# A change to a kernel

A Trainium2 kernel in raw Bass. Each change is traced through the code before it is run; then its result is given, and at the end why.

## The inputs

From the reference program:

~~~python
D_MODEL = 1024
BATCH = 1
SEQ = 256
DEPTH = 1
DEC_BATCH = 1
DEC_SEQ = 1024
PAST_LEN = 128
D_MIX = D_MODEL
POOL_WIDTH = D_MIX // 2
POOL_WINDOWS = (2, 4, 8, 16)
POOL_GROUP = POOL_WIDTH // len(POOL_WINDOWS)
MLSTM_WIDTH = D_MIX - POOL_WIDTH
MLSTM_HEADS = 4
MLSTM_HEAD_DIM = MLSTM_WIDTH // MLSTM_HEADS
CHUNK = 128
N_GATE_COLS = 4 * MLSTM_HEADS
OFF_POOL = 0
OFF_Q = OFF_POOL + POOL_WIDTH
OFF_K = OFF_Q + MLSTM_WIDTH
OFF_V = OFF_K + MLSTM_WIDTH
OFF_O = OFF_V + MLSTM_WIDTH
OFF_G = OFF_O + MLSTM_WIDTH
P_IN = OFF_G + N_GATE_COLS
N_GROUPS = 4
EXPERTS_PER_GROUP = 8
N_EXPERTS = N_GROUPS * EXPERTS_PER_GROUP
TOP_K_INNER = 2
D_EXPERT = D_MODEL // 2
MOE_BLOCK = 128
EPS = 1e-6
kernel_name = "hymba_pool_mlstm_hmoe_encoder"
_drawn_inputs = setup_inputs
def setup_inputs(seed: int = 0) -> dict:
    key = jax.random.key(seed)
    ks = jax.random.split(key, 20)
    f32 = jnp.float32
    nrm = lambda k, shape, s: jax.random.normal(k, shape, f32) * s
    H = MLSTM_HEADS
    i_bias = nrm(ks[6], (DEPTH, 2 * H), 0.1)
    f_bias = jnp.tile(jnp.linspace(3.0, 6.0, H, dtype=f32), 2)[None, :] + nrm(ks[7], (DEPTH, 2 * H), 0.1)
    return {
        "x_prompt": nrm(ks[0], (BATCH, SEQ, D_MODEL), 1.0),
        "x_sample": nrm(ks[1], (DEC_BATCH, DEC_SEQ, D_MODEL), 1.0),
        "norm1_g": 1.0 + nrm(ks[2], (DEPTH, D_MODEL), 0.05),
        "w_in": nrm(ks[3], (DEPTH, D_MODEL, P_IN), D_MODEL ** -0.5),
        "pool_w": nrm(ks[4], (DEPTH, len(POOL_WINDOWS), POOL_GROUP, POOL_GROUP), POOL_GROUP ** -0.5),
        "pool_scale": 1.0 + nrm(ks[5], (DEPTH, POOL_WIDTH), 0.1),
        "gate_b": jnp.concatenate([i_bias, f_bias], axis=-1),
        "head_norm_g": 1.0 + nrm(ks[8], (DEPTH, MLSTM_WIDTH), 0.05),
        "w_out": nrm(ks[9], (DEPTH, D_MIX, D_MODEL), D_MIX ** -0.5),
        "norm2_g": 1.0 + nrm(ks[10], (DEPTH, D_MODEL), 0.05),
        "router_group_w": nrm(ks[11], (DEPTH, D_MODEL, N_GROUPS), D_MODEL ** -0.5),
        "router_group_b": nrm(ks[12], (DEPTH, N_GROUPS), 0.01),
        "router_expert_w": nrm(ks[13], (DEPTH, D_MODEL, N_GROUPS, EXPERTS_PER_GROUP), D_MODEL ** -0.5),
        "router_expert_b": nrm(ks[14], (DEPTH, N_GROUPS, EXPERTS_PER_GROUP), 0.01),
        "expert_w_gate": nrm(ks[15], (DEPTH, N_EXPERTS, D_MODEL, D_EXPERT), D_MODEL ** -0.5),
        "expert_w_up": nrm(ks[16], (DEPTH, N_EXPERTS, D_MODEL, D_EXPERT), D_MODEL ** -0.5),
        "expert_w_down": nrm(ks[17], (DEPTH, N_EXPERTS, D_EXPERT, D_MODEL), D_EXPERT ** -0.5),
        "final_norm_g": 1.0 + nrm(ks[18], (D_MODEL,), 0.05),
    }
def setup_inputs(seed=0):
    import zlib
    import numpy as np
    out = dict(_drawn_inputs(seed))
    spreads = {}
    factors = {'router_group_b': 3.399, 'router_expert_b': 3.554}
    for name, (base, spread) in spreads.items():
        noise = np.random.default_rng([zlib.crc32(name.encode()), seed]).standard_normal(out[name].shape)
        drawn = base * np.exp(spread * noise) if base else spread * noise
        out[name] = __import__('jax').numpy.asarray(drawn.astype(out[name].dtype))
    for name, factor in factors.items():
        out[name] = (out[name] * factor).astype(out[name].dtype)
    return out
~~~

## The kernel

This version passes the check below. Parts that the changes do not touch are left out, as marked.

~~~python
from contextlib import ExitStack
import numpy as np
import concourse.bass as bass
from concourse import mybir
F32 = mybir.dt.float32
F32R = mybir.dt.float32r
BF16 = mybir.dt.bfloat16
I32 = mybir.dt.int32
ALU = mybir.AluOpType
ACT = mybir.ActivationFunctionType
AX = mybir.AxisListType
P = 128
KB = 1024
EPS = 1e-6
MASKED = -1e30
def build(nc, x_prompt, x_sample, norm1_g, w_in, pool_w, pool_scale, gate_b, head_norm_g, w_out,
          norm2_g, router_group_w, router_group_b, router_expert_w, router_expert_b,
          expert_w_gate, expert_w_up, expert_w_down, final_norm_g, y_prompt, y_sample):
    S0, D = x_prompt.shape[1:]
    S1 = x_sample.shape[1]
    T = S0 + S1
    NT = T // P
    C0 = S0 // P
    KD = D // P
    NG = pool_w.shape[1]
    WINDOWS = (2, 4, 8, 16)
    H = head_norm_g.shape[1] // P
    PW, MW = NG * P, H * P
    GR = router_group_w.shape[2]
    EPG = router_expert_w.shape[3]
    E = GR * EPG
    F = expert_w_gate.shape[3]
    KF = F // P
    NL = GR + E
    CAP = T
# ... lines 36 to 41 stand in the diff
    ogate_dram = nc.dram_tensor("ogateT", (MW, T), F32).ap()
    rows_dram = nc.dram_tensor("gate_rows", (NT, H // 2, 4, 2, P), F32).ap()
    units_dram = nc.dram_tensor("mlstm_units", (NT, H // 2, P, 5, 2, P), F32).ap()
# ... lines 45 to 48 left out
    def at(name, off, shape, dt):
        return nc.alloc_sbuf_tensor_at(name, shape, dt, offset=off)
    def const(name, shape, dt=F32):
        size = int(np.prod(shape[1:])) * (2 if dt == BF16 else 4)
        off = top[0]
        top[0] += (size + 31) // 32 * 32
        return at(name, off, shape, dt)
    ident = const("ident", [P, P])
# ... lines 57 to 70 left out
    rowval = const("rowval", [P, 2, NT], I32)
# ... lines 72 to 77 left out
    slot_i = const("slot_i", [P, NT, 2], I32)
    ROWS = top[0]
    inter_rows = const("inter_rows", [P, T])
    negm_rows = const("negm_rows", [P, T])
    mixf = at("mixf", ROWS, [P, 2, KD, P], F32)
    rt = at("rt", ROWS + 8 * KB, [P, 512], F32)
    sentinel = at("sentinel", ROWS, [80, E * CAP // 80], I32)
    mprev = const("mprev", [64, NT])
    mlast = const("mlast", [64, NT])
    rgs = const("rgs", [P, NT, GR])
# ... lines 88 to 94 stand in the diff
    xT_lo = at("xT_lo", X0 + 40 * KB, [P, KD, T], F32R)
    W0 = X0 + 80 * KB
    w_hi = at("w_hi", W0, [P, 4, KD, P], F32R)
    w_lo = at("w_lo", W0 + 16 * KB, [P, 4, KD, P], F32R)
    w_st = at("w_st", W0 + 32 * KB, [P, 2, KD, P], F32)
    Q0 = W0 + 40 * KB
# ... lines 101 to 111 left out
    g1_b = at("g1_b", A0 + 20 * KB, [P, D], F32)
# ... lines 113 to 117 left out
    END = V0 + 8 * KB
# ... lines 119 to 133 left out
    N_FAR = 4
# ... lines 135 to 143 left out
    def cbuf(name, shape, dt=F32):
# ... lines 145 to 151 left out
    x1 = at("x1", END - 4 * NT * D, [P, NT, D], F32)
    g2_b = at("g2_b", X0 + 72 * KB, [P, D], F32)
# ... lines 154 to 157 left out
    def mbuf(name, shape, dt=F32):
# ... lines 159 to 161 left out
    NST, NRG = 12, 6
    gx = mbuf("gx", [P, 2, D])
    yo = mbuf("yo", [P, 2, D])
    sg = mbuf("sg", [P, F])
    hh = mbuf("hh", [P, F])
    e_st = mbuf("e_st", [P, NST, 2, 512])
# ... lines 168 to 172 left out
    ht_lo = mbuf("ht_lo", [P, 2, KF, P], F32R)
    rows_to = mbuf("rows_to", [P, NT * E + 1], I32)
# ... lines 175 to 183 stand in the diff
    ctx = ExitStack()
    with ctx:
# ... lines 186 to 192 stand in the diff
        small_done, first_load = sem("small_done"), sem("first_load")
        pool_step, consts_done, bias_zero, edges_done, gate_slot_zero = (
            sem(n) for n in ("pool_step", "consts_done", "bias_zero", "edges_done", "gate_slot_zero"))
        sq_done, root_done, xn_done, xt_ready, xhi_done, xlo_done = (
            sem(n) for n in ("sq_done", "root_done", "xn_done", "xt_ready", "xhi_done", "xlo_done"))
        pads_zero, whi_done, wlo_done, proj_ready, act_took, gates_took, v_took = (
            sem(n) for n in ("pads_zero", "whi_done", "wlo_done", "proj_ready", "act_took", "gates_took", "v_took"))
        pooled, mixer_ready, ev_full = sem("pooled"), sem("mixer_ready"), sem("ev_full")
        g_abs, g_exp, g_ln, rows_ready, turned, dec_ready, cols_done, v_ones, inter_done, rows_out = (
            sem(n) for n in ("g_abs", "g_exp", "g_ln", "rows_ready", "turned", "dec_ready", "cols_done", "v_ones",
                             "inter_done", "rows_out"))
        blk_in = [sem(f"blk_in{i}") for i in range(5)]
        blk_out = [sem(f"blk_out{i}") for i in range(5)]
        masked, kq_ready, wgt_done, s_done = (sem(n) for n in ("masked", "kq_ready", "wgt_done", "s_done"))
        tile_in = [sem(f"tile_in{i}") for i in range(NT)]
        num_ready, kv_ready, rdn_done, state_done, h_done = (
            sem(n) for n in ("num_ready", "kv_ready", "rdn_done", "state_done", "h_done"))
# ... lines 210 to 216 stand in the diff
                             "mixhi_done", "mixlo_done"))
        out_ready, x1_done, x1root_done, xn2_done, x1T_ready, x1T_done, logits_ready, logits_taken = (
            sem(n) for n in ("out_ready", "x1_done", "x1root_done", "xn2_done", "x1T_ready", "x1T_done", "logits_ready",
                             "logits_taken"))
        xn2_out = [sem(f"xn2_out{i}") for i in range(2)]
        list_out = [sem(f"list_out{i}") for i in range(2)]
        chosen_done, rank_ready, slots_done, count_ready, rounds_done, wexp_done = (
            sem(n) for n in ("chosen_done", "rank_ready", "slots_done", "count_ready", "rounds_done", "wexp_done"))
        e_load = [sem(f"e_load{i}") for i in range(NST)]
        first_rows, later_rows = sem("first_rows"), sem("later_rows")
        gx_load = [sem(f"gx_load{i}") for i in range(2)]
        ehi_done, elo_done, piece_used, no_row, gx_zero, ext_ready, exhi_done, exlo_done = (
            sem(n) for n in ("ehi_done", "elo_done", "piece_used", "no_row", "gx_zero",
                             "ext_ready", "exhi_done", "exlo_done"))
        sg_done, h_ready, ht_ready, hthi_done, htlo_done, y_left, y_right, row_picked, row_placed = (
# ... lines 232 to 238 stand in the diff
        U, G, U_LAST, O, K, Q, VV = 0, NG - 1, NG, NG + 1, NG + 1 + H, NG + 1 + 2 * H, NG + 1 + 3 * H
# ... lines 240 to 291 left out
            return step not in (C0 - 1, NT - 1)
        def states_kept(n):
            return sum(carries(m // 2) for m in range(n))
        def unit_sem(n):
            return n if n < N_FAR else N_FAR + (n - N_FAR) % 4
        def unit_signals(n):
            return 32 if n < N_FAR else 16
        def units_signalled(i, upto=NU):
            return sum(unit_signals(n) for n in range(upto) if unit_sem(n) == i)
        def complete_after(t):
            return 2 * (C0 if t < C0 else max(t, NT - 1 + C0 - t) + 1)
        order = sorted(range(NT), key=complete_after)
# ... lines 304 to 325 left out
        def slot_loads(i, b):
            return 8 * i + 16 - 8 * b
# ... lines 328 to 332 left out
        def gu_piece(i, c):
            if isinstance(i, int) and i == 0:
                return c, c, c % NRG, 1
            return 12 * i - 4 + c, (8 + c) % NST, (2 + c) % NRG, i + c // 4
# ... lines 337 to 341 left out
        def _(sp):
            def slice_in(m):
# ... lines 344 to 353 left out
                c = COL[first] + (m - first) * P
# ... lines 355 to 361 stand in the diff
                (wpool[:, :, :], pool_w[0].rearrange("g c e -> c g e")),
# ... lines 363 to 366 left out
                (g2_cols[:, :], norm2_g[0].rearrange("(p k) -> p k", k=KD)),
                (rbias[:, 0:GR], router_group_b[0:1, :].broadcast_to([P, GR])),
                (rbias[:, GR:NL], router_expert_b[0:1].rearrange("a g e -> a (g e)").broadcast_to([P, E])),
            ):
                sp.dma_start(dst, src).then_inc(consts_in, 16)
# ... lines 372 to 387 left out
            def block_in(i):
# ... lines 389 to 399 left out
                rows = rows_dram[ck, pair, :, :, :]
                for tile, first, stop in stages[st]:
                    n = min(stop, 4) - first
                    sp.dma_start(tile[:, 0:n, :, :].rearrange("p j h n -> p (j h n)"),
                                 rows[first:first + n, :, :].rearrange("j h n -> (j h n)").unsqueeze(0)
                                 .broadcast_to([P, n * 2 * P])).then_inc(blk_in[st], 16)
# ... lines 406 to 412 left out
            def unit_load(n):
                step, d, ck = unit(n)
                if n >= N_FAR + 4:
                    sp.wait_ge(num_ready, n - 3)
                    wait(sp, kv_ready, states_kept(n - 3))
                arrived = tile_in[unit_sem(n)]
                first, stop = (WGT_B, KEY_B + 1) if d else (WGT_F, QI_F + 1)
                parts = 2 * (stop - first)
                src = units_dram[ck, :, :, first:stop, :, :].rearrange("b p j h n -> p b (j h) n")
                if n < N_FAR:
                    for pair in range(H // 2):
                        t = 2 * n + pair
                        sp.dma_start(first_units[:, 0:parts, t * P:(t + 1) * P], src[:, pair, :, :]).then_inc(arrived, 16)
                    return
                sp.dma_start(units[(n - N_FAR) % 4][:, :, 0:parts, :], src).then_inc(arrived, 16)
# ... lines 428 to 480 left out
                        mixer_in(i)
# ... lines 482 to 488 stand in the diff
                x_again(i)
            def piece_in(piece, src, d2):
                number, slot, _, _ = piece
                wait(sp, elo_done, number - NST + 1)
                dst = e_st[:, slot, :, :]
# ... lines 494 to 524 left out
            n_half = load_half_steps(sp)
            with sp.Fori(2, n_half) as j:
                step(2 * j)
                step(2 * j + 1)
# ... lines 529 to 542 stand in the diff
        def _(pool):
            def x_in_tile(t):
# ... lines 545 to 550 left out
            pool.memset(ident[:, :], 0.0).then_inc(pool_step, 1)
# ... lines 552 to 571 left out
            pool.iota(rowval[:, :, :], pattern=[[T, 2], [P, NT]], base=0, channel_multiplier=1).then_inc(consts_done, 1)
            pool.iota(sentinel[:, :], pattern=[[0, E * CAP // 80 // P], [1, P]], base=2 * T,
                      channel_multiplier=0).then_inc(pool_step, 1)
            pool.iota(ramp_i[:, 0:EPG], pattern=[[-1, EPG]], base=EPG, channel_multiplier=0).then_inc(pool_step, 1)
            pool.iota(ramp_i[:, EPG:EPG + E], pattern=[[1, E]], base=0, channel_multiplier=0).then_inc(pool_step, 1)
# ... lines 577 to 589 stand in the diff
                    logw = stage_part(stage_of(i), WGT_B if d else WGT_F)
                    ins = pool.affine_select(out=logw, in_=logw, compare_op=ALU.is_ge, fill=MASKED, base=0,
                                             pattern=[[0, 2], [sign, P]], channel_multiplier=-sign)
                ins.then_inc(masked, 1)
            def entries_out(i):
                pool.wait_ge(slots_done, i + 1)
                for k in range(2):
                    pool.indirect_dma_start(
                        out=list_dram, out_offset=bass.IndirectOffsetOnAxis(ap=slot_i[:, i, k:k + 1], axis=0),
                        in_=rowval[:, k, order[i]:order[i] + 1], in_offset=None).then_inc(list_out[i % 2], 16)
# ... lines 600 to 611 left out
            def rows_in(i, b):
                wait(pool, ext_ready, i - 1)
                if isinstance(i, int):
                    rows = rows_to[:, i:i + 1]
                else:
                    pool.tensor_copy(row_of[:, b:b + 1], rows_to[:, bass.ds(i, 1)]).then_inc(row_picked, 1)
                    pool.wait_ge(row_picked, i - 4)
                    pool.sem_inc(pool_past, 1)
                    rows = row_of[:, b:b + 1]
                pool.indirect_dma_start(
                    out=gx[:, b, :], out_offset=None, in_=xn2_dram,
                    in_offset=bass.IndirectOffsetOnAxis(ap=rows, axis=0),
                    bounds_check=2 * T - 1, oob_is_err=False).then_inc(gx_load[b], 16)
            def rows_out(i, b):
                pool.wait_ge(y_left, i + 1)
                pool.wait_ge(y_right, i + 1)
                pool.tensor_copy(row_to[:, b:b + 1], rows_to[:, bass.ds(i, 1)]).then_inc(row_placed, 1)
                pool.wait_ge(row_placed, i + 1)
                pool.sem_inc(pool_past, 1)
# ... lines 631 to 655 stand in the diff
                (a_hi, a_lo), (b_hi, b_lo) = a, b
                pe.matmul(out, a_hi, b_hi, start=start, stop=False)
# ... lines 658 to 661 left out
            def x_transposes(t):
# ... lines 663 to 665 left out
                for k in range(KD):
                    last = pe.transpose(psum[:, 4 + 2 * (t % 2) + k // 4, (k % 4) * P:(k % 4 + 1) * P],
# ... lines 668 to 673 left out
            def mix_pooled(g):
# ... lines 675 to 677 left out
                for s in range(len(SEGS)):
# ... lines 679 to 684 left out
                    for col, seq, m in parts:
                        first = pos[seq] + a + col - (S0 if seq else 0)
                        last = pe.matmul(out[:, col:col + m], wpool[:, g, :], u_ext[:, g, first:first + m],
# ... lines 688 to 706 left out
            for n, (kind, m, s) in enumerate(proj):
# ... lines 708 to 711 left out
                for k in range(KD):
                    last = product3(psum[:, n % 4, 0:length], (w_hi[:, m % 4, k, :], w_lo[:, m % 4, k, :]),
# ... lines 714 to 721 left out
                if kind == "o" and n + 1 < NPROJ and proj[n + 1][0] == "k":
                    pe.wait_ge(ev_full, place["a", NG - 1, 2] + 1)
                    pe.wait_ge(rows_ready, 1)
                    for c in range(NT):
                        for kind, row in enumerate((g_m, g_i, g_b)):
                            o = (c % 3) * 108 + kind * 36
                            last = pe.transpose(psum[:, 4 + c // 3, o:o + 36], row[0:36, c * P:(c + 1) * P],
                                                ident[0:36, 0:36])
                    last.then_inc(turned, 1)
                    for r in range(2 * H):
                        last = pe.matmul(psum[:, 7, 256 + r * NT:256 + (r + 1) * NT], one_row(32 * (r // H) + r % H), mlast[:, :],
                                         start=True, stop=True)
                    last.then_inc(dec_ready, 1)
            for t in range(NT):
# ... lines 736 to 741 left out
                for k in range(KD):
                    tok = slice(t * P, (t + 1) * P)
                    last = product3(psum[:, n % 4, :], (xT_hi[:, k, tok], xT_lo[:, k, tok]),
                                    (w_hi[:, :, k, :], w_lo[:, :, k, :]), k == 0, k == KD - 1)
                last.then_inc(proj_ready, 1)
            def unit_rows(n):
                step, d, ck = unit(n)
                pe.wait_ge(tile_in[unit_sem(n)], units_signalled(unit_sem(n), n + 1))
                if n >= 2:
                    pe.wait_ge(h_done, n - 1)
                    wait(pe, state_done, states_kept(n - 1))
                for h in range(H):
# ... lines 754 to 756 left out
                    last = pe.matmul(out, unit_part(n, h), v[:, ck, h, :], start=from_zero(step), stop=True)
                last.then_inc(num_ready, 1)
                for h in range(H):
                    keys = unit_part(n, 2 * H + h) if d else kT[:, h, ck * P:(ck + 1) * P]
                    if carries(step):
                        last = pe.matmul(psum[:, 4 * (n % 2) + 2 + h // 2, (h % 2) * (P + 1):(h % 2 + 1) * (P + 1)],
# ... lines 763 to 765 left out
            def h_transposes(i):
# ... lines 767 to 769 left out
                for k in range(H):
                    last = pe.transpose(psum[:, 4 if i else 2, k * P:(k + 1) * P],
# ... lines 772 to 850 left out
            def gate_up(i, b):
                pe.wait_ge(exlo_done, i + 1)
                wait(pe, h_ready, i)
                for c in range(8):
                    number, _, r, _ = gu_piece(i, c)
                    pe.wait_ge(elo_done, number + 1)
                    for kk in range(2):
                        k = 2 * (c // 2) + kk
                        last = product3(psum[:, c % 2, :], (ex_hi[:, b, k, :], ex_lo[:, b, k, :]),
                                        (e_hi[:, r, kk, :], e_lo[:, r, kk, :]), k == 0, k == KD - 1)
                    last.then_inc(piece_used, 1)
            def down(piece, i, b, turned=None):
# ... lines 863 to 865 left out
                for c in range(4):
                    number, _, r, _ = piece(c)
                    pe.wait_ge(elo_done, number + 1)
                    for half in range(2):
                        last = product3(psum[:, 4 + half, :], (ht_hi[:, b, c, :], ht_lo[:, b, c, :]),
                                        (e_hi[:, r, half, :], e_lo[:, r, half, :]), c == 0, c == 3)
                    last.then_inc(piece_used, 1)
                    if turned is not None and c == 1:
                        h_turn(turned)
            def h_turn(i):
                pe.wait_ge(h_ready, i + 1)
                for k in range(KF):
                    last = pe.transpose(psum[:, 6, k * P:(k + 1) * P], hh[:, k:F:KF], ident[:, :])
                last.then_inc(ht_ready, 1)
            def step(i, b):
                gate_up(i, b)
# ... lines 882 to 887 stand in the diff
            step(1, 1)
            step(2, 0)
            step(3, 1)
            n_half = load_half_steps(pe)
            with pe.Fori(2, n_half) as j:
# ... lines 893 to 897 left out
        def _(act):
            steps = [0]
            def link(ins):
                steps[0] += 1
                ins.then_inc(act_step, 1)
                act.wait_ge(act_step, steps[0])
# ... lines 904 to 1146 left out
            n_half = load_half_steps(act)
# ... lines 1148 to 1150 left out
            last_i = 2 * n_half - 1
            for c in range(4):
                hi_part(last_piece(last_i, c))
                if c == 0:
# ... lines 1155 to 1164 stand in the diff
        def _(dve):
            steps = [0]
            def link(ins):
                steps[0] += 1
                ins.then_inc(dve_step, 1)
                dve.wait_ge(dve_step, steps[0])
            def w_part(m):
                dve.wait_ge(whi_done, m + 1)
                dve.tensor_tensor(w_lo[:, m % 4, :, :], w_st[:, m % 2, :, :], w_hi[:, m % 4, :, :].bitcast(F32),
                                  ALU.subtract).then_inc(wlo_done, 1)
            def x_part(t):
                dve.wait_ge(xhi_done, t + 1)
                b = 4 + 2 * (t % 2)
                for half in range(2):
                    k = slice(4 * half, 4 * half + 4)
                    ins = dve.tensor_tensor(xT_lo[:, k, t * P:(t + 1) * P],
                                            psum[:, b + half, :].rearrange("p (k n) -> p k n", k=4),
                                            xT_hi[:, k, t * P:(t + 1) * P].bitcast(F32), ALU.subtract)
                ins.then_inc(xlo_done, 1)
            dve.memset(epsc[:, :], EPS)
            dve.memset(onec[:, :], 1.0).then_inc(small_done, 1)
# ... lines 1186 to 1192 stand in the diff
                if t >= 2:
                    dve.wait_ge(xt_ready, t - 1)
                dve.scalar_tensor_tensor(out=xn[:, t % 2, :], in0=x_in[:, t % 3, :], scalar=stat[:, 1, t:t + 1],
                                         in1=g1_b[:, :], op0=ALU.mult, op1=ALU.mult).then_inc(xn_done, 1)
# ... lines 1197 to 1260 left out
            def gate_rows_stabilised():
# ... lines 1262 to 1267 left out
                for a, b in ((0, S0), (S0, T)):
                    ins = dve.tensor_tensor_scan(g_m[:, a:b], g_b[:, a:b], g_e[:, a:b], 0.0, ALU.add, ALU.max)
                link(ins)
                m_end = ends(g_m)
# ... lines 1272 to 1278 stand in the diff
                                              op0=ALU.mult, op1=ALU.subtract))
                link(dve.tensor_tensor(chunked(g_f), chunked(g_e), per_chunk(mlast), ALU.subtract))
# ... lines 1281 to 1284 left out
                dve.tensor_tensor(mlast[:, :], mprev[:, :], mlast[:, :], ALU.subtract).then_inc(rows_ready, 1)
# ... lines 1286 to 1396 left out
            def residual(i):
# ... lines 1398 to 1400 left out
                x1_t = x1[:, t, :].rearrange("p (a n) -> p a n", a=2)
                dve.tensor_tensor(x1_t, x1_t, two(2 * b), ALU.add).then_inc(x1_done, 1)
            def second_norm(i):
                b, t = i % 2, order[i]
                dve.wait_ge(x1root_done, i + 1)
                link(dve.reciprocal(stat[:, 3, i:i + 1], stat[:, 3, i:i + 1]))
# ... lines 1407 to 1413 stand in the diff
            gtop, gr, etop, er, etop2 = (rt[:, 52 + i:53 + i] for i in range(5))
            eq, oh_g, oh_e = rt[:, 60:68], rt[:, 68:72], rt[:, 72:88]
            esel, esel2 = rt[:, 88:96], rt[:, 96:104]
            emask, both, prod, rank = rt[:, 128:160], rt[:, 160:224], rt[:, 224:288], rt[:, 288:320]
            slot_f = rt[:, 320:322]
# ... lines 1419 to 1465 left out
            for t in range(NT + 1):
# ... lines 1467 to 1478 left out
                if t + 4 < NT:
# ... lines 1480 to 1496 stand in the diff
                    k = slice(4 * half, 4 * half + 4)
                    ins = dve.tensor_tensor(ex_lo[:, b, k, :], psum[:, 2 + half, :].rearrange("p (k n) -> p k n", k=4),
                                            ex_hi[:, b, k, :].bitcast(F32), ALU.subtract)
                ins.then_inc(exlo_done, 1)
            def ht_lo_part(i, b):
                dve.wait_ge(hthi_done, i + 1)
                dve.tensor_tensor(ht_lo[:, b, :, :], psum[:, 6, :].rearrange("p (k n) -> p k n", k=KF),
                                  ht_hi[:, b, :, :].bitcast(F32), ALU.subtract).then_inc(htlo_done, 1)
            def y_half(i, b, whole):
# ... lines 1506 to 1515 stand in the diff
                if not split:
                    lo_part(gu_piece(i, 2))
                if not isinstance(i, int) or i >= 2:
                    y_half(i - 2, b, down_piece(i - 1, 3)[0] + 1)
                for c in range(max(split, 3), 8):
# ... lines 1521 to 1527 stand in the diff
                lo_part(gu_piece(0, c))
            dve.memset(rows_to[:, NT * E:NT * E + 1], 2 * T).then_inc(no_row, 1)
            for c in range(2, 6):
                if c == 5:
# ... lines 1532 to 1545 stand in the diff
            with dve.Fori(2, n_half) as j:
                step(2 * j, 0)
                step(2 * j + 1, 1)
            last_i = 2 * n_half - 1
            for c in range(4):
                lo_part(last_piece(last_i, c))
# ... lines 1552 to 1575 stand in the diff
def kernel(**inputs):
    import numpy as _np
# ... lines 1578 to 1591 left out
~~~

## The check

Each version is built for the chip and then run in the instruction-level simulator with its race detector on. The run must end, and the outputs must be finite and agree with the reference within bounds. A version can fail by a data race, a semaphore race, a deadlock, NaN or inf, wrong values, a read of memory that it has not written, or a refusal by the build. The simulator fills memory that was never written with NaN and refuses most reads of bytes that still belong to an earlier tile. The race detector takes semaphore waits and drains, with what follows from them, as order. Queue order serves between TensorE's matmuls and transposes, except in the row-tile case below; on another engine it does not order a compute instruction's write after an earlier compute instruction's read, whatever the distance. It also counts as data races, when nothing orders them, two engines on one PSUM bank and 32-partition quadrant, reads included; two matmuls from different row tiles of one tiling mode into one bank and quadrant; and two Pool instructions in which different Q7 cores both read or both write the same 16 partitions, the cores being counted from each operand's start partition. A wait on an engine's compute instruction covers its earlier compute instructions. Most reads of SBUF or PSUM bytes last written under another tensor's name are refused, padding included.

## Change 1, to the kernel above

~~~diff
--- before.py
+++ after.py
@@ -36,6 +36,7 @@
     SEGS = [(0, 512), (512, 512), (1024, 256)]
     assert (NT, KD, NG, H, KF, E) == (10, 8, 4, 4, 4, 32) and D == 1024
     xn2_dram = nc.dram_tensor("xn2_scratch", (2 * T, D), F32).ap()
+    w_dram = nc.dram_tensor("entry_weights", (2 * T, 1), F32).ap()
     y_dram = nc.dram_tensor("expert_rows", (2 * T + P, D), F32).ap()
     list_dram = nc.dram_tensor("row_lists", (CAP * E, 1), I32).ap()
     pooled_dram = nc.dram_tensor("pooledT", (PW, T), F32).ap()
@@ -88,7 +89,7 @@
     rd21 = const("rd21", [P, NT])
     wts = const("wts", [P, 4, NT])
     chosen = const("chosen", [P, NT, E], BF16)
-    half_steps = const("half_steps", [1, 4], I32)
+    half_steps = const("half_steps", [P, 4], I32)
     R0 = (top[0] + 63) // 64 * 64
     X0 = R0
     xT_hi = at("xT_hi", X0, [P, KD, T], F32R)
@@ -175,9 +176,14 @@
     row_of = mbuf("row_of", [P, 2], I32)
     row_to = mbuf("row_to", [P, 2], I32)
     assert m_off[0] <= END - 4 * NT * D
-    gf_b = at("gf_b", X0, [P, D], F32)
-    f_y = at("f_y", X0 + 4 * KB, [P, NT, 2, D], F32)
-    f_sq = at("f_sq", X0 + (4 + 8 * NT) * KB, [P, D], F32)
+    w_rows = at("w_rows", ROWS, [2 * NT, P], F32)
+    w_row = at("w_row", ROWS + KB, [P, 2], F32)
+    slot_e = at("slot_e", ROWS + KB + 64, [P, NT, 2], I32)
+    in_last = at("in_last", ROWS + KB + 192, [P, NT, 2], F32)
+    last_key = at("last_key", ROWS + KB + 320, [P, NT, 2], F32)
+    last_min = at("last_min", ROWS + KB + 448, [P, NT], F32)
+    rest_rows = at("rest_rows", ROWS + KB + 512, [P, NT, 2], I32)
+    last_rows = at("last_rows", ROWS + KB + 640, [P, NT], I32)
     psum = nc.alloc_psum_tensor("psum", [P, 8, 512], F32)
     def two(i):
         return psum[:, i:i + 2, :]
@@ -186,7 +192,7 @@
         ctx.enter_context(nc.allow_non_contiguous_dma(reason="one word to a partition"))
         def sem(name):
             return ctx.enter_context(nc.semaphore(name))
-        consts_in, g1_in, list_set, rw_done = sem("consts_in"), sem("g1_in"), sem("list_set"), sem("rw_done")
+        consts_in, norms_in, table_set, rw_done = sem("consts_in"), sem("norms_in"), sem("table_set"), sem("rw_done")
         x_load = [sem(f"x_load{i}") for i in range(3)]
         w_load = [sem(f"w_load{i}") for i in range(2)]
         ev_out = [sem(f"ev_out{i}") for i in range(4)]
@@ -210,7 +216,6 @@
         wo_load = [sem(f"wo_load{i}") for i in range(2)]
         wohi_done, wolo_done = sem("wohi_done"), sem("wolo_done")
         c_in = [sem(f"c_in{i}") for i in range(2)]
-        g2_in = sem("g2_in")
         xc_in = [sem(f"xc_in{i}") for i in range(2)]
         hsum_done, hss_done, hroot_done, hrecip_done, hn_done, hT_ready, mixf_done, mixhi_done, mixlo_done = (
             sem(n) for n in ("hsum_done", "hss_done", "hroot_done", "hrecip_done", "hn_done", "hT_ready", "mixf_done",
@@ -232,7 +237,9 @@
             sem(n) for n in ("sg_done", "h_ready", "ht_ready", "hthi_done", "htlo_done", "y_left", "y_right",
                              "row_picked", "row_placed"))
         y_out = [sem(f"y_out{i}") for i in range(2)]
-        f_out, gf_in, f_sum, f_root, f_done = sem("f_out"), sem("gf_in"), sem("f_sum"), sem("f_root"), sem("f_done")
+        f_out, f_root, f_done = sem("f_out"), sem("f_root"), sem("f_done")
+        weights_step = sem("weights_step")
+        factor_in = [sem(f"factor_in{i}") for i in range(2)]
         pool_past = sem("pool_past")
         dve_step, act_step = sem("dve_step"), sem("act_step")
         block = ctx.enter_context(nc.Block())
@@ -355,7 +362,7 @@
                 sp.dma_start(w_st[:, m % 2, :, :],
                              w_in[0, :, c:c + P].rearrange("(p k) n -> p k n", k=KD)).then_inc(w_load[m % 2], 16)
             sp.dma_start(x_in[:, 0, :], tokens(0, x_prompt, x_sample)).then_inc(first_load, 16)
-            sp.dma_start(g1_b[:, :], norm1_g[0:1, :].broadcast_to([P, D])).then_inc(g1_in, 16)
+            sp.dma_start(g1_b[:, :], norm1_g[0:1, :].broadcast_to([P, D])).then_inc(norms_in, 16)
             slice_in(0)
             slice_in(1)
             for dst, src in (
@@ -482,7 +489,7 @@
             sp.wait_ge(h_done, NU)
             sp.wait_ge(state_done, states_kept(NU))
             x_again(0)
-            sp.dma_start(g2_b[:, :], norm2_g[0:1, :].broadcast_to([P, D])).then_inc(g2_in, 16)
+            sp.dma_start(g2_b[:, :], norm2_g[0:1, :].broadcast_to([P, D])).then_inc(norms_in, 16)
             x_again(1)
             for i in range(2, NT):
                 mixer_in(i)
@@ -529,14 +536,11 @@
             last = 2 * n_half - 1
             for c in range(4):
                 down_in(last_piece(last, c), last, c)
-            for b in range(2):
-                sp.wait_ge(y_out[b], 16 * n_half)
-            sp.dma_start(gf_b[:, :], final_norm_g.rearrange("(a d) -> a d", a=1).broadcast_to([P, D])).then_inc(gf_in, 16)
-            for t in range(NT):
-                for k in range(2):
-                    sp.dma_start(f_y[:, t, k, :], y_dram[k * T + t * P:k * T + (t + 1) * P, :]).then_inc(tile_in[t], 16)
-            for t in range(NT):
-                sp.wait_ge(f_done, t + 1)
+            sp.wait_ge(elo_done, gu_piece(last, 4)[0] + 1)
+            sp.dma_start(e_st[:, gu_piece(0, 0)[1], :, :].rearrange("p a n -> p (a n)"),
+                         final_norm_g.rearrange("(a d) -> a d", a=1).broadcast_to([P, D])).then_inc(norms_in, 16)
+            for i, t in enumerate(order):
+                sp.wait_ge(f_done, i + 1)
                 sp.dma_start(tokens(t, y_prompt, y_sample), x1[:, t, :]).then_inc(f_out, 16)
             sp.wait_ge(f_out, 16 * NT)
         @block.gpsimd
@@ -577,13 +581,13 @@
             pool.wait_ge(pool_step, 6)
             pool.tensor_copy(ramp[:, :], ramp_i[:, 0:EPG]).then_inc(consts_done, 1)
             pool.tensor_copy(ebase[:, :], ramp_i[:, EPG:EPG + E]).then_inc(consts_done, 1)
-            pool.dma_start(list_dram.rearrange("(q n) a -> q (n a)", q=80), sentinel[:, :]).then_inc(list_set, 16)
+            pool.dma_start(list_dram.rearrange("(q n) a -> q (n a)", q=80), sentinel[:, :]).then_inc(table_set, 16)
             for i, (kind, c, s) in enumerate(ring):
                 a, n = SEGS[s]
                 dram = ogate_dram if kind == "o" else pooled_dram
                 pool.wait_ge(ev_full, i + 1)
                 pool.dma_start(dram[c * P:(c + 1) * P, a:a + n], ev[:, i % 4, 0:n]).then_inc(ev_out[i % 4], 16)
-            pool.wait_ge(list_set, 16)
+            pool.wait_ge(table_set, 16)
             for i in range(NB):
                 pool.wait_ge(blk_in[stage_of(i)], stage_signals(stage_of(i), i + 1))
                 for d, sign in enumerate((1, -1)):
@@ -631,25 +635,61 @@
                 pool.indirect_dma_start(
                     out=y_dram, out_offset=bass.IndirectOffsetOnAxis(ap=row_to[:, b:b + 1], axis=0),
                     in_=yo[:, b, :], in_offset=None, bounds_check=2 * T - 1, oob_is_err=False).then_inc(y_out[b], 16)
+            def weights_in(i, b):
+                rows = rows_to[:, i:i + 1] if isinstance(i, int) else row_of[:, b:b + 1]
+                pool.indirect_dma_start(
+                    out=w_row[:, b:b + 1], out_offset=None, in_=w_dram,
+                    in_offset=bass.IndirectOffsetOnAxis(ap=rows, axis=0),
+                    bounds_check=2 * T - 1, oob_is_err=False).then_inc(factor_in[b], 16)
+            def add_rows(i, rows, earlier):
+                arrived = tile_in[order[i]]
+                if earlier:
+                    pool.wait_ge(arrived, units_signalled(order[i]) + 16 * earlier)
+                pool.indirect_dma_start(
+                    out=x1[:, order[i], :], out_offset=None, in_=y_dram,
+                    in_offset=bass.IndirectOffsetOnAxis(ap=rows, axis=0), compute_op=ALU.add,
+                    bounds_check=2 * T - 1, oob_is_err=False).then_inc(arrived, 16)
             pool.wait_ge(gx_zero, 1)
             pool.wait_ge(first_rows, 16)
             rows_in(0, 0)
             rows_in(1, 1)
+            pool.wait_ge(weights_step, 3)
+            pool.dma_start(w_dram.rearrange("(q p) a -> q (p a)", p=P), w_rows[:, :]).then_inc(table_set, 16)
             pool.wait_ge(no_row, 1)
             pool.wait_ge(later_rows, 16)
             rows_in(2, 0)
+            pool.wait_ge(table_set, 32)
+            weights_in(0, 0)
+            weights_in(1, 1)
             rows_in(3, 1)
             rows_out(0, 0)
+            weights_in(2, 0)
+            weights_in(3, 1)
             rows_in(4, 0)
             rows_out(1, 1)
+            weights_in(4, 0)
             n_half = load_half_steps(pool)
             with pool.Fori(2, n_half) as j:
                 rows_in(2 * j + 1, 1)
                 rows_out(2 * j - 2, 0)
+                weights_in(2 * j + 1, 1)
                 rows_in(2 * j + 2, 0)
                 rows_out(2 * j - 1, 1)
+                weights_in(2 * j + 2, 0)
             rows_out(2 * n_half - 2, 0)
+            pool.wait_ge(weights_step, 4)
+            pool.wait_ge(y_out[1], 16 * n_half - 16)
+            pool.wait_ge(y_out[0], 16 * n_half)
+            for i in range(NT):
+                add_rows(i, rest_rows[:, i, 0:1], 0)
+            for i in range(2):
+                add_rows(i, rest_rows[:, i, 1:2], 1)
             rows_out(2 * n_half - 1, 1)
+            for i in range(2, NT):
+                add_rows(i, rest_rows[:, i, 1:2], 1)
+            pool.wait_ge(y_out[1], 16 * n_half)
+            for i in range(NT):
+                add_rows(i, last_rows[:, i:i + 1], 2)
         @block.tensor
         def _(pe):
             def product3(out, a, b, start, stop):
@@ -882,6 +922,9 @@
                 ex_transposes(i + 1, 1 - b)
                 down(lambda c: down_piece(i, c), i - 1, 1 - b, turned=i)
             ex_transposes(0, 0)
+            pe.wait_ge(weights_step, 1)
+            pe.transpose(psum[0:2 * NT, 7, 0:P], wts[:, 0:2, :].rearrange("p k t -> p (k t)"),
+                         ident[:, :]).then_inc(weights_step, 1)
             gate_up(0, 0)
             ex_transposes(1, 1)
             h_turn(0)
@@ -1155,10 +1198,11 @@
                     y_half(last_i - 1, 0, down_piece(last_i, 3)[0] + 1)
             y_half(last_i, 1, last_piece(last_i, 3)[0] + 1)
             for t in range(NT):
-                act.wait_ge(f_sum, t + 1)
+                act.wait_ge(tile_in[order[t]], units_signalled(order[t]) + 48)
                 if t >= 1:
                     act.wait_ge(f_root, t)
-                link(act.activation(f_sq[:, :], x1[:, t, :], ACT.Square, accum_out=wts[:, 2, t:t + 1]))
+                link(act.activation(e_st[:, gu_piece(0, 1)[1], :, :].rearrange("p a n -> p (a n)"), x1[:, order[t], :], ACT.Square,
+                                    accum_out=wts[:, 2, t:t + 1]))
                 act.activation(wts[:, 3, t:t + 1], wts[:, 2, t:t + 1], ACT.Sqrt, bias=epsc[:, :],
                                scale=1.0 / D).then_inc(f_root, 1)
         @block.vector
@@ -1186,7 +1230,7 @@
             for first, width in ((0, 8), (pos[0] + S0, 8), (pos[1] + S1, 8)):
                 ins = dve.memset(u_ext[:, :, first:first + width], 0.0)
             ins.then_inc(pads_zero, 1)
-            dve.wait_ge(g1_in, 16)
+            dve.wait_ge(norms_in, 16)
             for t in range(NT):
                 dve.wait_ge(root_done, t + 2)
                 link(dve.reciprocal(stat[:, 1, t:t + 1], stat[:, 1, t:t + 1]))
@@ -1272,7 +1316,7 @@
                 for a, b in ((0, C0), (C0, NT)):
                     dve.tensor_tensor(mprev[:, a + 1:b], m_end[:, a:b - 1], b_end[:, a:b - 1], ALU.add)
                 link(dve.tensor_copy(mlast[:, :], m_end))
-                dve.wait_ge(list_set, 16)
+                dve.wait_ge(table_set, 16)
                 by_direction(lambda r, o, i: dve.tensor_scalar(negm_rows[r, o], g_m[r, i], -1.0, None, ALU.mult))
                 dve.tensor_tensor(chunked(g_i), per_chunk(mprev), chunked(g_m), ALU.subtract)
                 link(dve.scalar_tensor_tensor(out=g_b[:, :], in0=g_f[:, :], scalar=-1.0, in1=g_m[:, :],
@@ -1407,7 +1451,7 @@
                 if i >= 2:
                     dve.wait_ge(xn2_out[b], 32 * (i // 2))
                 if i == 0:
-                    dve.wait_ge(g2_in, 16)
+                    dve.wait_ge(norms_in, 32)
                 dve.scalar_tensor_tensor(out=xn2[:, b, :], in0=x1[:, t, :], scalar=stat[:, 3, i:i + 1],
                                          in1=g2_b[:, :], op0=ALU.mult, op1=ALU.mult).then_inc(xn2_done, 1)
             lg, el = rt[:, 16:16 + GR], rt[:, 16 + GR:16 + NL]
@@ -1480,17 +1524,37 @@
                     head_reciprocal(t + 4, t + 4, t + 5)
             list_rows(NT - 1)
             dve.wait_ge(count_ready, 1)
-            link(dve.tensor_reduce(rt[0:1, 330:331], psum[0:1, 7, 128:128 + E], AX.X, ALU.max))
-            link(dve.tensor_scalar(half_steps[0:1, 1:2], rt[0:1, 330:331], -1.0, None, ALU.add))
-            link(dve.tensor_scalar(half_steps[0:1, 2:3], half_steps[0:1, 1:2], 7, None, ALU.logical_shift_right))
-            dve.tensor_scalar(half_steps[0:1, 0:1], half_steps[0:1, 2:3], 4, None,
+            link(dve.tensor_reduce(rt[:, 330:331], psum[:, 7, 128:128 + E], AX.X, ALU.max))
+            link(dve.tensor_scalar(half_steps[:, 1:2], rt[:, 330:331], -1.0, None, ALU.add))
+            link(dve.tensor_scalar(half_steps[:, 2:3], half_steps[:, 1:2], 7, None, ALU.logical_shift_right))
+            dve.tensor_scalar(half_steps[:, 0:1], half_steps[:, 2:3], 4, None,
                               ALU.logical_shift_left).then_inc(rounds_done, 1)
             dve.wait_ge(wexp_done, 1)
             dve.tensor_scalar(wts[:, 1, :], rd21[:, :], 1.0, None, ALU.add)
             link(dve.tensor_reduce(wts[:, 0, :], rgs[:, :, :], AX.X, ALU.add))
             link(dve.tensor_tensor(wts[:, 2, :], wts[:, 0, :], wts[:, 1, :], ALU.mult))
             link(dve.reciprocal(wts[:, 0, :], wts[:, 2, :]))
-            link(dve.tensor_tensor(wts[:, 1, :], wts[:, 0, :], rd21[:, :], ALU.mult))
+            dve.tensor_tensor(wts[:, 1, :], wts[:, 0, :], rd21[:, :], ALU.mult).then_inc(weights_step, 1)
+            link(dve.memset(w_row[:, :], 0.0))
+            def weights_out():
+                dve.wait_ge(weights_step, 2)
+                dve.tensor_copy(w_rows[:, :], psum[0:2 * NT, 7, 0:P]).then_inc(weights_step, 1)
+            def entry_tables():
+                first_slot = rt[:, 331:332]
+                dve.tensor_scalar(first_slot, half_steps[:, 2:3], float(E * P), None, ALU.mult)
+                link(dve.tensor_scalar(slot_e[:, :, :], slot_i[:, :, :], E - 1, None, ALU.bitwise_and))
+                link(dve.tensor_scalar(last_key[:, :, :], slot_e[:, :, :], float(E - 1), None, ALU.is_equal))
+                link(dve.scalar_tensor_tensor(out=in_last[:, :, :], in0=slot_i[:, :, :], scalar=first_slot,
+                                              in1=last_key[:, :, :], op0=ALU.is_ge, op1=ALU.mult))
+                for i in range(NT):
+                    entries = rowval[:, :, order[i]]
+                    dve.scalar_tensor_tensor(out=rest_rows[:, i, :], in0=in_last[:, i, :], scalar=2.0 * T, in1=entries,
+                                             op0=ALU.mult, op1=ALU.add)
+                    ins = dve.scalar_tensor_tensor(out=last_key[:, i, :], in0=in_last[:, i, :], scalar=-2.0 * T, in1=entries,
+                                                   op0=ALU.mult, op1=ALU.add)
+                link(ins)
+                link(dve.tensor_reduce(last_min[:, :], last_key[:, :, :], AX.X, ALU.min))
+                dve.tensor_scalar(last_rows[:, :], last_min[:, :], 2.0 * T, None, ALU.add).then_inc(weights_step, 1)
             def ex_lo_part(i, b):
                 dve.wait_ge(exhi_done, i + 1)
                 for half in range(2):
@@ -1506,10 +1570,12 @@
                 dve.wait_ge(piece_used, whole)
                 wait(dve, y_out[b], outs_before(i, b))
                 dve.tensor_copy(yo[:, b, 512:1024], psum[:, 5, :]).then_inc(y_right, 1)
-            def hidden(i):
+            def hidden(i, b):
                 dve.wait_ge(sg_done, i + 1)
+                dve.wait_ge(factor_in[b], slot_loads(i, b))
                 wait(dve, ht_ready, i)
-                dve.tensor_tensor(hh[:, :], psum[:, 1, :], sg[:, :], ALU.mult).then_inc(h_ready, 1)
+                dve.scalar_tensor_tensor(out=hh[:, :], in0=psum[:, 1, :], scalar=w_row[:, b:b + 1], in1=sg[:, :],
+                                         op0=ALU.mult, op1=ALU.mult).then_inc(h_ready, 1)
             def step(i, b, split=0):
                 for c in range(split, 2):
                     lo_part(gu_piece(i, c))
@@ -1521,7 +1587,7 @@
                     lo_part(gu_piece(i, c))
                 for c in range(4):
                     lo_part(down_piece(i, c))
-                hidden(i)
+                hidden(i, b)
                 ex_lo_part(i + 1, 1 - b)
                 ht_lo_part(i, b)
             for c in range(2):
@@ -1532,14 +1598,16 @@
                     dve.wait_ge(xn2_out[0], 32 * (NT // 2))
                 lo_part(gu_piece(0, c))
             ex_lo_part(0, 0)
+            weights_out()
             for c in range(6, 8):
                 lo_part(gu_piece(0, c))
             for c in range(4):
                 lo_part(gu_piece(1, c))
-            hidden(0)
+            hidden(0, 0)
             ex_lo_part(1, 1)
             ht_lo_part(0, 0)
             step(1, 1, split=4)
+            entry_tables()
             step(2, 0)
             step(3, 1)
             n_half = load_half_steps(dve)
@@ -1552,24 +1620,17 @@
                 if c == 0:
                     y_half(last_i - 1, 0, down_piece(last_i, 3)[0] + 1)
             y_half(last_i, 1, last_piece(last_i, 3)[0] + 1)
-            def final_sum(t):
-                dve.wait_ge(tile_in[t], 32 + units_signalled(t))
-                link(dve.scalar_tensor_tensor(out=x1[:, t, :], in0=f_y[:, t, 0, :], scalar=wts[:, 0, t:t + 1],
-                                              in1=x1[:, t, :], op0=ALU.mult, op1=ALU.add))
-                dve.scalar_tensor_tensor(out=x1[:, t, :], in0=f_y[:, t, 1, :], scalar=wts[:, 1, t:t + 1],
-                                         in1=x1[:, t, :], op0=ALU.mult, op1=ALU.add).then_inc(f_sum, 1)
             def final_norm(t):
                 dve.wait_ge(f_root, t + 1)
                 link(dve.reciprocal(wts[:, 3, t:t + 1], wts[:, 3, t:t + 1]))
                 if t == 0:
-                    dve.wait_ge(gf_in, 16)
-                dve.scalar_tensor_tensor(out=x1[:, t, :], in0=x1[:, t, :], scalar=wts[:, 3, t:t + 1],
-                                         in1=gf_b[:, :], op0=ALU.mult, op1=ALU.mult).then_inc(f_done, 1)
-            for t in range(NT + 1):
-                if t < NT:
-                    final_sum(t)
-                if t >= 1:
-                    final_norm(t - 1)
+                    dve.wait_ge(norms_in, 48)
+                x1_t = x1[:, order[t], :]
+                dve.scalar_tensor_tensor(out=x1_t, in0=x1_t, scalar=wts[:, 3, t:t + 1],
+                                         in1=e_st[:, gu_piece(0, 0)[1], :, :].rearrange("p a n -> p (a n)"),
+                                         op0=ALU.mult, op1=ALU.mult).then_inc(f_done, 1)
+            for t in range(NT):
+                final_norm(t)
 _INS = ["x_prompt", "x_sample", "norm1_g", "w_in", "pool_w", "pool_scale", "gate_b", "head_norm_g", "w_out",
         "norm2_g", "router_group_w", "router_group_b", "router_expert_w", "router_expert_b",
         "expert_w_gate", "expert_w_up", "expert_w_down", "final_norm_g"]
~~~

### Trace

1. Hunks in order.
- `w_dram` (2T,1) is added, and `half_steps` goes from [1,4] to [P,4].
- `gf_b`, `f_y`, `f_sq` go. `w_rows`, `w_row`, `slot_e`, `in_last`, `last_key`, `last_min`, `rest_rows`, `last_rows` are placed at ROWS up to ROWS+1704.
- `g1_in`, `g2_in`, `gf_in` merge into `norms_in`. `list_set` becomes `table_set`. `weights_step` and `factor_in[2]` are new, and `f_sum` goes.
- SP loads the final gain into `e_st` slot 0 and stores tiles in `order`.
- Pool gains `weights_in` and accumulating `add_rows` on `tile_in`.
- PE adds a transpose into bank 7, partitions 0:20.
- ACT squares into `e_st` slot 1.
- DVE computes the counts on all partitions, builds the tables, scales `hh` by `w_row`, and drops `final_sum`.

2. Is `norms_in` ambiguous? DVE waits 16 for g1. SP issues g2 only after `h_done` and `state_done`, which follow DVE's use of g1. The third load follows the last expert's `elo_done`, long after DVE's wait for 32. The waits 16, 32, 48 each have one set of increments. `table_set` is alike: the second increment follows `weights_step` 3, which DVE posts after its own wait for 16.

3. Is `weights_step` ordered? DVE makes it 1 after `wts[:, 1, :]`, PE waits 1 and makes it 2, DVE waits 2 and makes it 3, and `entry_tables` on DVE makes it 4. It is a chain. PE transposes before `gate_up(0, 0)` and needs nothing later, so no cycle appears. Bank 7 is not touched by `gate_up` (0, 1), `ex_transposes` (DVE reads banks 2, 3), `down` (4, 5) or `h_turn` (6).

4. Are the table shapes right? The transpose of `wts[:, 0:2, :]` is [20,128], row k*NT+t. The DMA puts it at (k*NT+t)*128+p = k*T+t*P+p, which equals `rowval`. `w_rows` is written on 20 partitions and read on 20. `w_row` is zeroed before `weights_step` 3, so a skipped row gives 0. Its bytes overlap `mixf`, whose last use precedes `residual(NT - 1)`. The new name is written before its first read.

5. Is the all-partition count read legal? `rt[:, 330:331]` now reads `psum[:, 7, 128:128 + E]` on 128 partitions. The matmul behind `count_ready` is left out, so its output height cannot be read here. This stays an open risk.

6. Entry tables. `first_slot` = (rounds-1)*4096. `ebase` is a ramp of 0 to 31, which agrees with slot = rank*32+e. An entry of expert 31 in the last round gives 1 in `in_last`. `rest_rows` then becomes entry+2560 and is skipped, and `last_rows` becomes min(entry-2560)+2560 = entry. With no such entry, `last_rows` is at least 2560 and is skipped. A token's two experts differ, so only one can be in the last step. `first_slot` is followed by two links before it is read as a scalar. `last_key` is rewritten only after the link behind `in_last`. Every value stays below 2^24.

7. Is the `w_row` overwrite safe? Factor waits are `slot_loads`: i=0 gives 16, i=1 gives 16, i=2 gives 32, i=3 gives 32. DVE order is hidden(0), hidden(1), y_half(0), hidden(2), y_half(1), hidden(3). `weights_in(2, 0)` and `weights_in(3, 1)` follow `rows_out(0, 0)`, which waits `y_right` 1, after hidden(1). `weights_in(4, 0)` follows `y_right` 2, after hidden(2). In the loop, `weights_in(2j+1, 1)` follows `y_right` 2j-1 in step 2j, after hidden(2j-1). The value's slot is protected.

8. Is the index buffer protected as well? From i=5 on `rows_in` writes `row_of[:, b]` with `pool.tensor_copy`, and `weights_in` makes a second DMA read it as offsets. Take column 1. In j=2: copy for 5, row gather 5, `rows_out(2, 0)`, `weights_in(5, 1)` reading `row_of[:, 1]`, `rows_in(6, 0)`, `rows_out(3, 1)`, `weights_in(6, 0)`. In j=3, `rows_in(7, 1)` waits `ext_ready` 6 and copies into `row_of[:, 1]`.

9. What does `ext_ready` 6 give? It is the transposes of step 5, which cover the `gx` gather of 5. They say nothing about the weight gather of 5. The completion of that gather is `factor_in[1]`, and the only printed waiter is DVE in `hidden(5, 1)`.

10. Does another wait carry hidden(5) to Pool before the copy? `rows_out(3, 1)` waits `y_left` 4 and `y_right` 4. `y_half(3)` stands in DVE's step(5) before `hidden(i, b)`, so hidden(5) comes after it. PE's `ex_transposes(5)` belongs to step 4. `row_picked` for 6 proves earlier Pool instructions done, but not an asynchronous DMA. So the copy for 7 is not ordered behind the completion of weight gather 5, nor is any later one. At least one round gives many trips. The Trainium skill's page "DMA: Bandwidth & Descriptors" has Q7 cores generate software descriptors. If the offsets are accounted to that Pool work, the `row_picked` wait covers the read. If they belong to the DMA until completion, it is a race. Which one is used is not printed.

11. Final adds. y_out[1] ≥ 16n-16 and y_out[0] ≥ 16n cover all but the last scatter. That scatter's rows are exactly the ones `rest_rows` skips, and the passing scatters of neighbouring steps are also unordered on `y_dram`. Each tile's three adds wait +16 and +32, and ACT waits +48, so accumulates on the same bytes are serial, as the DMA page asks.

12. `e_st` reuse. Slot 0's last piece is 12*last, number `gu_piece(last, 4)`, and SP waits exactly its `elo_done`. ACT writes slot 1 after `tile_in` +48, behind the last `y_right`. `final_norm` waits `f_root`, so `x1` is read and then overwritten in order.

13. Weighing. Semaphores, tables, `w_row` and the final adds close. The one access without a completion wait is the copy into `row_of[:, b]` behind the weight gather two steps earlier. It would be met on every schedule if the detector counts offset reads as the DMA's own. The unseen height of the count matmul comes second. A data race is a little likelier than a pass.

Verdict before the run: it fails with a data race (chance of passing: 49 in 100).

### Result

The version failed with a data race.

~~~text
RaceCondition: Single-core race (core 0)
WRITE(row_of_144) without proper synchronization with prior op READ(row_of_144) that updates factor_in1 to 48, but this WRITE only waited on factor_in1 >= 32.
Prior Instruction I-1233 :  PL DMACopy out=[dt.float32@w_row_147_set+1:[[2, 128], [1, 1]]] in=[dt.float32@entry_weights_set:[[1, 2560], [1, 1]], dt.int32@row_of_144_set+1:[[2, 128], [1, 1]], R[Pool_val_2559_1231]] queue=qPoolDynamic mode=Copy oob_is_err=False cce_op=AluOpType.bypass single_packet=False ant_dge_precooked=False  update:S[factor_in1]+=16
Current Instruction I-1201 :  PL TensorCopy out=[dt.int32@row_of_144_set+1:[[2, 128], [1, 1]]] in=[dt.int32@rows_to_143_set:R[Pool_tmp_1206][[321, 128], [1, 1]]]  update:S[row_picked]++1
~~~

## Trying a fix

Steps 8 to 10 found it: `factor_in1` 48 is weight gather 5 on column 1, and `TensorCopy` I-1201 is the copy for 7, ordered only behind 32. The copy needs gather i-2's full count in either column; `rows_in` serves both.

~~~diff
--- before.py
+++ after.py
@@ -619,4 +619,5 @@
                     rows = rows_to[:, i:i + 1]
                 else:
+                    pool.wait_ge(factor_in[b], slot_loads(i - 2, b))
                     pool.tensor_copy(row_of[:, b:b + 1], rows_to[:, bass.ds(i, 1)]).then_inc(row_picked, 1)
                     pool.wait_ge(row_picked, i - 4)
~~~

The copy for 7 waits `slot_loads(5, 1)` = 48, and the copy for 6 waits `slot_loads(4, 0)` = 48, both from gathers already issued, so no cycle arises. Gather i is issued after this wait. The remaining risk lies after the loop: the last scatter into `y_dram` runs beside the accumulating gathers, whose source is written as the whole tensor. Unseen lines may also matter; a pass is somewhat likelier. Chance of passing: 66 in 100.

The patched version stopped with an error in the simulator.

~~~text
RuntimeError: Attempt to update semaphore #160 tile_in0 in software dma but it must start at 0 and instead its value is 32
~~~

### A second try, on top of the first

The first fault is gone, and a second one that it hid now shows. The message says `tile_in0` stands at 32 when a software DMA first updates it. SP's `unit_load` raises `tile_in`, with 32 for a far unit, and `add_rows` then puts Pool increments on the same semaphores. A software DMA needs one that starts at 0, so every `tile_in` is unfit, not only `tile_in0`. Declared names add up to about 154 and `tile_in0`, the 61st, is #160, so ten more likely do not fit. `table_set` is raised only by Pool DMAs, stands at 32 by then, and all its uses are printed. Its waits must count whole passes over the tiles: 32 + 160 per pass, and 512 for ACT, since adds of one pass finish in any order.

~~~diff
--- before.py
+++ after.py
@@ -644,7 +644,7 @@
                     bounds_check=2 * T - 1, oob_is_err=False).then_inc(factor_in[b], 16)
             def add_rows(i, rows, earlier):
-                arrived = tile_in[order[i]]
+                arrived = table_set
                 if earlier:
-                    pool.wait_ge(arrived, units_signalled(order[i]) + 16 * earlier)
+                    pool.wait_ge(arrived, 32 + 16 * NT * earlier)
                 pool.indirect_dma_start(
                     out=x1[:, order[i], :], out_offset=None, in_=y_dram,
@@ -1200,5 +1200,5 @@
             y_half(last_i, 1, last_piece(last_i, 3)[0] + 1)
             for t in range(NT):
-                act.wait_ge(tile_in[order[t]], units_signalled(order[t]) + 48)
+                act.wait_ge(table_set, 32 + 48 * NT)
                 if t >= 1:
                     act.wait_ge(f_root, t)
~~~

`table_set` starts at 0 for its first Pool DMA. Pool waits for 192 before the second pass and 352 before the third, and ACT for 512, so each count covers whole passes and later increments follow the counted ones. No add waits on anything ACT does after its wait for 512, so no cycle. What remains is the last scatter into `y_dram` beside second-pass reads: disjoint rows, but a race if the source counts whole. A pass is somewhat likelier. Chance of passing: 62 in 100.

The patched version passed the check.

The pass bears out both cures, though the patched version was not run on a chip. ACT's 512 holds every tile until all adds end, giving up the per-tile overlap, and Pool's 192 puts the whole first pass before the last scatter. "whose source is written as the whole tensor": the message shows that only for the weight gather. "every `tile_in` is unfit": `unit_sem` reaches only 0 to 7. The semaphore shortage was a guess. In the first try, "The copy needs gather i-2's full count in either column" holds from the copy for 7 on: weight gathers 3 and 4 take their offsets from `rows_to`, so the copies for 5 and 6 did not need the new wait.

## Why change 1 failed

An indirect DMA's read of its offsets stays open until its own completion semaphore; the first message carries that rule. In the passing kernel only the row gather read `row_of`, and `wait(pool, ext_ready, i - 1)` stood behind the transposes of its data.

The second rule is on the page "DMA: Bandwidth & Descriptors" of the Trainium skill: a DMA's semaphore must be 0 at its first use. The simulator applies it to a software DMA even where SP's DMAs had raised the semaphore rightly. Before the change SP alone was shown raising `tile_in`, with the loads of `f_y` on top of the units, so no software DMA met a count already there.

Harm of the index overwrite on a chip is unclear. Q7 software builds the descriptors, and nothing printed here tells when the offsets are last read.

The trace in hindsight. The verdict was right. Step 4 has one false clause, "so a skipped row gives 0". `w_row` is zeroed once, so from i = 2 on a row skipped by the bounds check keeps the factor that an earlier step left in that column. This does no harm to the result, because the scatter skips the same row, and it has no part in either fault.

The result settles step 10's doubt, "If they belong to the DMA until completion, it is a race". Steps 4 and 5 rested on left-out lines (the last use of `mixf`, the height of the count matmul). The patched version leaves the count read alone and passes.

Step 11 weighed the counts of the adds but not the value at which their semaphores start, and so missed the second fault. For the same reason step 13's word that the semaphores close is false. Step 11 closed the reads of `y_dram` against the last scatter by the row values alone; the patched version still has second-pass reads unordered with that scatter, and the check reports no race there.

To carry over. When a second indirect DMA is made to read an index buffer that is reused, check that the next write of that buffer is ordered behind this DMA's own completion, for example by a wait on its semaphore or by a wait for an instruction that itself follows such a wait. A wait tied to the first gather's data, when that gather is issued before the new one, or to an earlier use of the new one, does not cover it. When a semaphore is reused for software DMAs, check also that it stands at 0 at the first of them.
